# A change to a kernel

A Trainium2 kernel in raw Bass. Each change is traced through the code before it is run; then its result is given, and at the end why.

## The inputs

From the reference program:

~~~python
D_MODEL = 1024
BATCH = 1
SEQ = 512
DEPTH = 1
MOBA_HEADS = 8
MOBA_HEAD_DIM = 64
MOBA_BLOCK = 256
MOBA_TOPK = 3
MOBA_Q_CHUNK = 32
GLA_HEADS = 4
GLA_DK = D_MODEL // 2 // GLA_HEADS
GLA_DV = D_MODEL // GLA_HEADS
GLA_GATE_RANK = 16
GLA_GATE_TAU = 16.0
GLA_CHUNK = 64
T5_BUCKETS = 32
T5_MAX_DIST = 128
D_FF = 4 * D_MODEL
EPS = 1e-6
MOBA_WIDTH = MOBA_HEADS * MOBA_HEAD_DIM
GLA_K_WIDTH = GLA_HEADS * GLA_DK
GLA_V_WIDTH = GLA_HEADS * GLA_DV
IN_SPLIT_SIZES = (MOBA_WIDTH, MOBA_WIDTH, MOBA_WIDTH,
                  GLA_K_WIDTH, GLA_K_WIDTH, GLA_V_WIDTH, GLA_GATE_RANK, GLA_V_WIDTH,
                  D_MODEL, D_MODEL)
IN_SPLIT_POINTS = tuple(sum(IN_SPLIT_SIZES[:i + 1]) for i in range(len(IN_SPLIT_SIZES) - 1))
D_IN = sum(IN_SPLIT_SIZES)
DEPTH_2 = 2
FOX_HEADS = 8
FOX_HEAD_DIM = 64
FOX_WIDTH = FOX_HEADS * FOX_HEAD_DIM
RET_HEADS = 4
RET_HEAD_DIM = 128
RET_WIDTH = RET_HEADS * RET_HEAD_DIM
MIX_WIDTH = FOX_WIDTH + RET_WIDTH
D_FF_2 = 4 * D_MODEL
def setup_inputs(seed=0):
    out = dict(first_inputs(seed))
    for name, value in second_inputs(seed + 1).items():
        if name != "x":
            out[name + "_2"] = value
    return out
def setup_inputs(seed=0):
    import zlib
    import numpy as np
    out = dict(_drawn_inputs(seed))
    spreads = {}
    factors = {'moba_q_norm_g': 8.0,
     'moba_k_norm_g': 8.0,
     'gla_gate_bias': 3.581,
     'gla_out_norm_g': 3.25,
     'ret_gn_g_2': 8.0}
    for name, (base, spread) in spreads.items():
        noise = np.random.default_rng([zlib.crc32(name.encode()), seed]).standard_normal(out[name].shape)
        drawn = base * np.exp(spread * noise) if base else spread * noise
        out[name] = jnp.asarray(drawn.astype(out[name].dtype))
    for name, factor in factors.items():
        out[name] = (out[name] * factor).astype(out[name].dtype)
    return out
~~~

## The kernel

This version passes the check below. Parts that the changes do not touch are left out, as marked.

~~~python
from contextlib import ExitStack
import numpy as np
import concourse.bass as bass
from concourse import mybir
F32 = mybir.dt.float32
F32R = mybir.dt.float32r
U32 = mybir.dt.uint32
ALU = mybir.AluOpType
ACT = mybir.ActivationFunctionType
AX = mybir.AxisListType
KB = 1024
S = 512
# ... lines 13 to 48 left out
        self.handle, self.n, self.at = handle, 0, {}
    def up(self, *key, by=1):
        self.n += by
        if Signal.counting:
            assert key not in self.at, key
            self.at[key] = self.n
        assert self.at[key] == self.n, key
        return self.handle, by
# ... lines 57 to 66 left out
    def wait_ge(self, *events):
        most = {}
        for signal, value in events:
            if value > max(self.past.get(signal, 0), most.get(signal, 0)):
                most[signal] = value
        for signal, value in most.items():
            self.past[signal] = value
            self.e.wait_ge(signal.handle, value)
# ... lines 75 to 154 left out
        _, nk, ncol, o = self.slabs[n][part]
# ... lines 156 to 162 left out
class Walk:
    def __init__(self, weights, own, high=nothing, low=nothing, sums=nothing):
        self.weights, self.own = weights, own
        self.high, self.low, self.sums = high, low, sums
# ... lines 167 to 290 left out
    def thin(self, x, tile, evict):
        i, b = self.piece(), self.next_bank()
        for k in range(8):
            tile(i, b, k)
            self.tick()
        self.read_by[x] = i
        self.release(i)
        evict(i, b)
# ... lines 299 to 314 left out
    def tok(self, x, tile, evict):
        first = self.banks
# ... lines 317 to 331 left out
        for _ in range(n):
# ... lines 333 to 393 left out
def build(nc, xT, w_in, gate_up, w_bm, w_bg, w_out, w_up, w_down, w_in2, w_out2, w_ff1, w_ff2,
          consts, params, out, vrev, cneg):
    ctx = ExitStack()
    with ctx:
        base = -(-nc.sbuf_base // 64) * 64
        def at(name, off_kb, shape, dt=F32):
            return nc.alloc_sbuf_tensor_at(name, shape, dt, offset=base + int(off_kb * KB))
        def signal(name):
            return Signal(ctx.enter_context(nc.semaphore(name)))
        gemm, pe_attn, pe_gla, pe_ret, pe_sum = PE = [
            signal(f"s_pe_{n}") for n in ("gemm", "attention", "gla", "retention", "sum")]
        w_low, vec_x, vec_attn, vec_gla, vec_ret, vec_norm = DVE = [
            signal(f"s_dve_{n}") for n in ("weight_low", "tile", "attention", "gla", "retention", "norm")]
        w_high, act_x, act_attn, act_gla, act_ret, act_norm = SCA = [
# ... lines 408 to 412 left out
        prm_in, cst_in, cm2_in, oh_in, gup_in, xr_in = (
            signal(f"s_{n}_in") for n in ("prm", "cst", "cm2", "oh", "gup", "xr"))
# ... lines 415 to 436 left out
        ws += [at(f"wxs{i}", 115 + off, [128, 2, 4, 128]) for i, off in enumerate((54, 62, 84))]
        Phi, Plo = at("Phi", 48, [128, 8, S], F32R), at("Plo", 64, [128, 8, S], F32R)
        Qhi, Qlo = at("Qhi", 80, [128, 8, S], F32R), at("Qlo", 96, [128, 8, S], F32R)
# ... lines 440 to 446 stand in the diff
        gmask = at("gmask", g0 + 3.5, [128, 128], U32)
        stat = at("stat", g0 + 4, [128, 128])
        rcol = at("rcol", g0 + 4.5, [128, 16])
        rB = at("rB", g0 + 5, [128, S])
        tB = at("tB", g0 + 7, [128, S])
# ... lines 452 to 464 stand in the diff
        val = [at(f"val{i}", g0 + 14 + 2 * i, [128, S]) for i in range(2)]
        def pair_ring(name, off):
# ... lines 467 to 471 left out
        PT = [at(f"PT{i}", g0 + 66 + 6.5 * i, [128, 13, 128], F32R) for i in range(2)]
        ym = at("ym", g0 + 84, [128, 4, S])
# ... lines 474 to 480 stand in the diff
        Sst = at("Sst", g0 + 12, [128, 8, 256])
        b16 = at("b16", g0 + 20, [128, S])
        tm1 = at("tm1", g0 + 22, [128, S])
# ... lines 484 to 490 left out
        xr = at("xr", g0 + 60, [128, 8, S])
        rl = [at("rl0", g0 + 28, [128, S]), at("rl1", g0 + 30, [128, S])]
# ... lines 493 to 498 stand in the diff
        x_high, x_low = ([at(f"x{what}{m}", off, [128, 4, 256], F32R) for m, off in enumerate(offs, 1)] for what, offs in (
            ("h", (g0 + 36, g0 + 40, g0 + 44, g0 + 48)), ("l", (g0 + 70, g0 + 74, g0 + 92, 119))))
# ... lines 501 to 504 left out
        fpS = [at(f"x_pS{i}", g0 + 12 + 2 * i, [128, S]) for i in range(2)] + [rB, tB]
# ... lines 506 to 526 left out
        def decay(h):
            return dec[:, h - 1, :] if h else accq[:, :]
# ... lines 529 to 532 left out
        def tensor(e):
# ... lines 534 to 577 left out
            def product(F, g, p):
                def step(i, name, piece, b, k0, k):
# ... lines 580 to 585 left out
                    else:
                        m = {"Q5": 1, "Q6": 2, "Q7": 3, "Q4": 4}[name] - 1
                        on.wait_ge(vec_x["T low", F, m + 1])
# ... lines 589 to 612 left out
            class Attention:
# ... lines 614 to 616 left out
                def scores(self, n):
# ... lines 618 to 621 left out
                    on.wait_ge(vec_x["q low", a, h], dup[h // 2 % 2][h % 2]["low", a, h], *free[b])
# ... lines 623 to 634 left out
                def weigh(self, h):
                    a, o = self.a, banks[7][:, :]
                    on.wait_ge(vec_attn["low", a, 4 * h + 3], *self.values, *free[7])
# ... lines 638 to 647 left out
            t.then_inc(*pe_sum.up("idle"))
            def rms_mean(key, *events):
                on.wait_ge(*events, *free[4])
                e.matmul(banks[4][:, :], onec[:, :], accq[:, :], start=True, stop=True).then_inc(*pe_sum.up(*key))
                free[4] = [act_norm["rms ln", key[1]]]
            def first_scale():
# ... lines 654 to 656 left out
                t.then_inc(*pe_sum.up("rtok"))
                free[5] = [act_norm["rtok ln"]]
            moba = Heads(0)
            def qk_mean(m):
# ... lines 661 to 664 left out
                t = e.matmul(banks[b][:, :], blk, sq[m % 2][:, :], start=True, stop=True)
                t.then_inc(*pe_sum.up("qk", m))
# ... lines 667 to 677 left out
            P0 = tile(Phi, Plo, lambda k: [vec_x["P", 0, k]])
# ... lines 679 to 681 left out
            def first_biases():
                on.wait_ge(vec_x["t5col"], oh_in["in"])
                for b, c in ((6, 0), (7, 320)):
                    on.wait_ge(*free[b])
                    t = e.matmul(banks[b][:, 0:320], t5col[:, :], oh[:, c:c + 320], start=True, stop=True)
                    t.then_inc(*pe_sum.up("t5", b))
                    free[b] = [vec_x["rev", b]]
            w.after(4, first_biases)
            def ev_values(a):
                def evict(i, n, b):
                    free[b] = [vec_x["v low", a, n]]
                return evict
            w.tok("P", tile_tok(Phi, Plo, lambda k: [vec_x["P", 0, k]]), ev_values(0))
            w.beside.append(attention_order(w, moba, Attention(0, moba, vv, pS, PT, [vec_x["v low", 0, 3]])))
            w.pace = 0.42
            for what, j in MOBA_TILES:
                w.gemm("P", 8, P0, ev_val(j) if what == "val" else frees((vec_x, ("ev",))))
            for half in range(2):
                w.tok("P", tile_tok(Phi, Plo, lambda k: [vec_x["P", 0, k]]), frees((vec_x, ("ev",))))
# ... lines 701 to 714 stand in the diff
                for _ in range(5):
                    yield
                for hd in range(4):
# ... lines 718 to 726 left out
                    for i in range(3):
                        sl = slice(128 * i, 128 * i + 128)
                        t = e.transpose(banks[5][:, sl], kiv[:, sl], ident)
                    t.then_inc(*pe_gla.up("turned", hd))
                    free[5] = [act_gla["kd", hd]]
                    yield
                    yield
                    for n in range(3):
                        b = 5 - n % 2
                        on.wait_ge(act_gla["kd", hd], *free[b])
# ... lines 737 to 739 left out
                        free[b] = [vec_gla["state", hd, n] if n else act_gla["state", hd, 0]]
# ... lines 741 to 744 left out
                    for vh in range(2):
# ... lines 746 to 751 left out
                        for n in range(1, 4):
                            on.wait_ge(act_gla["state", hd, n - 1])
# ... lines 754 to 786 left out
                w.gemm("P", 8, tile(Phi, Plo, lambda k: [vec_x["P", 1, k]]), frees((vec_x, ("ev",))))
            for j in range(8):
                w.gemm("Q", 8, tile(Qhi, Qlo, lambda k: [vec_x["Q", "mixed", k]]), frees((vec_x, ("ev",))))
            def ff(F, first, begun, whole, P_):
# ... lines 791 to 813 left out
            P2 = tile(Phi, Plo, lambda k: [vec_x["P", 2, k]])
            w.two("P", P2, [frees((vec_x, ("up", 0)))] * 2,
                  between=lambda: rms_mean(("rms", 1), vec_norm["sum2", 7]))
            for j in ff(0, None, 2, 6, P2):
                pass
# ... lines 819 to 826 stand in the diff
                if j == 1:
                    w.beside.append(spaced([lambda: centre(N)], 3))
                    w.pace = 1.0
            def mean(N, hf, after_sum, rest=None):
                sl = HALVES[hf]
                on.wait_ge(vec_norm["acc", N, *after_sum], *free[4])
                t = e.matmul(banks[4][:, sl], onec[:, :], accq[:, sl], start=True, stop=rest is None)
                if rest is not None:
                    on.wait_ge(vec_x["late", N, rest, hf])
                    t = e.matmul(banks[4][:, sl], onec[:, :], H[:, rest, sl], start=False, stop=True)
                t.then_inc(*pe_sum.up("mean", N, hf))
                free[4] = [act_norm["mean", N, hf]]
            def scale(N, hf, after_squares, rest=None):
                sl = HALVES[hf]
                on.wait_ge(vec_norm["acc2", N, *after_squares], *free[5])
                t = e.matmul(banks[5][:, sl], onec[:, :], acc2[:, sl], start=True, stop=rest is None)
                if rest is not None:
                    on.wait_ge(act_norm["square", N, rest, hf])
                    t = e.matmul(banks[5][:, sl], onec[:, :], sq[rest % 2][:, sl], start=False, stop=True)
                t.then_inc(*pe_sum.up("scale", N, hf))
                free[5] = [vec_norm["variance", N, hf]]
            def last_three(N, F, nxt, last_wide=False):
                tail = [w.piece(1) for _ in range(3)]
                low = [w.next_bank() for _ in range(3)]
                high = [w.next_bank(), 6, 7]
                Q_ = tile(Qhi, Qlo, lambda k: [vec_x["hidden", F, 3, k] if N % 2 else vec_x["Q", "out", N, k]])
                def part(p, hf, ks):
                    b = (low, high)[hf][p]
# ... lines 855 to 889 left out
                    P_ = tile(Phi, Plo, lambda k: [vec_norm["low", N, k, hf]])
# ... lines 891 to 901 left out
                P_ = tile(Phi, Plo, lambda k: [vec_norm["low", N, k, 1]])
# ... lines 903 to 912 left out
                return tile(Phi, Plo, lambda k: [vec_norm["low", N, k, 0], vec_norm["low", N, k, 1]])
            P3 = tile(Phi, Plo, lambda k: [vec_x["P", 3, k]])
            for L in range(2):
# ... lines 916 to 941 left out
                w.thin("P", tile_thin(Phi, Plo, ready), lambda i, b: frees((vec_x, ("ev",)))(i, 0, b))
# ... lines 943 to 951 left out
                w.tok("P", tile_tok(Phi, Plo, ready), ev_values(a))
# ... lines 953 to 966 left out
                def ev_rv(i, n, b, L=L, centred=centred):
                    free[b] = [vec_ret["v", L, n]]
                    w.late[b] = n > 0
                    def centre():
# ... lines 971 to 976 left out
                w.tok("P", tile_tok(Phi, Plo, ready), ev_rv)
# ... lines 978 to 1053 left out
        def turns_over(a):
            return [vec_attn["y", a, 7], vec_attn["max", a, 31], pe_attn["weighed", a, 7], pe_attn["turned", a, 31]]
        def vector(e):
            on = Waits(e)
            def low(i, u, freed):
# ... lines 1059 to 1068 left out
                t.then_inc(*w_low.up("low", i))
# ... lines 1070 to 1074 left out
            h_over = [[] for _ in range(8)]
# ... lines 1076 to 1083 left out
            class Attention:
# ... lines 1085 to 1098 left out
                def turn(self, n):
# ... lines 1100 to 1103 left out
                    e.tensor_tensor(lo, src, hi.bitcast(F32), ALU.subtract).then_inc(*vec_attn.up("low", a, n))
# ... lines 1105 to 1109 left out
                def low(self, j):
                    N = 2 * self.a - 2
                    split_low(Qhi[:, j, :], Qlo[:, j, :], yf[:, :], act_x["Q", "out", N, j], ("Q", "out", N, j))
            def queries_low(a, heads, j, src, scale):
                heads.room(w, j)
                for h in (2 * j, 2 * j + 1):
# ... lines 1116 to 1119 left out
                    t.then_inc(*vec_x.up("q low", a, h))
                heads.made[j] += 1
            def keys_low(a, heads, j, src):
                heads.room(w, j)
                for h in (2 * j, 2 * j + 1):
# ... lines 1125 to 1127 left out
                    t = e.tensor_tensor(kl[r, :], src[r, :], kh[r, :].bitcast(F32), ALU.subtract)
                    t.then_inc(*vec_x.up("k low", a, h))
                heads.made[j] += 1
            def ev_values(a, vv_, scale=None):
                def evict(i, n, b):
# ... lines 1133 to 1135 left out
                    t = e.scalar_tensor_tensor(out=lo, in0=o8, scalar=scale(n) if scale else 1.0, in1=hi.bitcast(F32),
                                               op0=ALU.mult, op1=ALU.subtract)
                    t.then_inc(*vec_x.up("v low", a, n))
                return evict
            e.memset(ones[:, :], 1.0).then_inc(*vec_norm.up("ones"))
            e.memset(onec[:, :], 1.0 / 1024).then_inc(*vec_norm.up("onec"))
            e.memset(onev[:, :], 1.0 / 256).then_inc(*vec_norm.up("onev"))
            e.memset(rB[:, :], 1.0).then_inc(*vec_norm.up("idle"))
# ... lines 1144 to 1150 left out
            for k in range(11):
                if k < 8:
                    split_low(Phi[:, k, :], Plo[:, k, :], H[:, k, :], act_x["P", 0, k], ("P", 0, k),
# ... lines 1154 to 1156 left out
                if k == 3:
                    on.wait_ge(act_norm["first", 0])
                    e.tensor_copy(accq[:, :], sq[0][:, :]).then_inc(*vec_norm.up("sum", 0))
                elif k > 3:
                    on.wait_ge(act_norm["first", k - 3], vec_norm["sum", k - 4])
                    t = e.tensor_tensor(accq[:, :], accq[:, :], sq[(k - 3) % 2][:, :], ALU.add)
                    t.then_inc(*vec_norm.up("sum", k - 3))
            on.wait_ge(cm2_in["in"])
# ... lines 1165 to 1170 stand in the diff
                    w.settle()
                else:
                    w.next_bank()
                w.owed.append(lambda: qk_scaled(m))
                w.after(2, w.settle)
            def qk_scaled(m):
# ... lines 1177 to 1179 left out
                t = e.scalar_tensor_tensor(out=v[:, :], in0=v[:, :], scalar=gain, in1=s[:, :], op0=ALU.mult, op1=ALU.mult)
# ... lines 1181 to 1185 left out
            def ev_val(m):
                def evict(i, c, b):
                    on.wait_ge(gemm["tile", i, c], act_norm["rms", 0], act_norm["first", 7], vec_norm["sum", 7])
                    if m > 1:
                        on.wait_ge(vec_x["k low" if m % 2 else "q low", 0, 2 * (m // 2 - 1) + 1])
                    t = e.tensor_tensor(val[m % 2][:, :], banks[b][:, :], rB[:, :], ALU.mult)
# ... lines 1192 to 1194 left out
            def ev_scaled(dst, *events):
                todo = iter(dst)
                def evict(i, c, b):
                    on.wait_ge(gemm["tile", i, c], act_norm["rms", 0], *events)
                    e.tensor_tensor(next(todo), banks[b][:, :], rB[:, :], ALU.mult).then_inc(*vec_x.up("ev", i, c))
# ... lines 1200 to 1202 left out
            def first_biases():
                for b, c in ((6, 0), (7, 320)):
                    on.wait_ge(pe_sum["t5", b])
# ... lines 1206 to 1217 left out
            for half in range(2):
                def ev_gv(i, n, b, half=half):
                    on.wait_ge(gemm["tile", i, n], act_norm["rtok"])
                    t = e.tensor_scalar(gv[:, n, 512 * half:512 * half + 512], banks[b][:, :], rtok[:, n:n + 1],
                                        None, ALU.mult)
# ... lines 1223 to 1225 left out
            def ev_thin(dst, *events):
                def evict(i, b):
                    m = weights.width(i)
                    on.wait_ge(gemm["tile", i, 0], *events)
                    e.tensor_copy(dst, banks[b][32:32 + m, :]).then_inc(*vec_x.up("thin", i))
                    on.wait_ge(vec_x["thin", i])
# ... lines 1232 to 1239 stand in the diff
            e.memset(rst[:, 0:S:64], 0.0).then_inc(*vec_gla.up("rst"))
            e.memset(AT[:, :, :], 0.0).then_inc(*vec_gla.up("AT"))
            def gates(hd):
                qd, kt = gqk[:, hd, :], gqk[:, 4 + hd, :]
                gd = gst[:, 8 * (hd % 2):8 * (hd % 2) + 3]
                on.wait_ge(act_gla["ln", "gate", hd], *([vec_gla["q", hd - 1]] if hd else []))
# ... lines 1246 to 1248 left out
                e.tensor_tensor(tm1[:, :], tm2[:, :], tm1[:, :], ALU.subtract).then_inc(*vec_gla.up("log", hd))
                yield
                on.wait_ge(vec_gla["log", hd], vec_gla["rst"], *([vec_gla["q", hd - 1]] if hd else []))
                t = e.tensor_tensor_scan(b16[:, :], rst[:, :], tm1[:, :], 0.0, ALU.mult, ALU.add)
                t.then_inc(*vec_gla.up("scan", hd))
                first, second = (bass.AP(tensor=b16[:, :].tensor, offset=o, ap=[[S, 128], [128, 3]]) for o in (128 + 63, 127))
                on.wait_ge(vec_gla["scan", hd], *([act_gla["e", hd - 1]] if hd else []))
                e.tensor_tensor(gd, first, second, ALU.add).then_inc(*vec_gla.up("g", hd))
                half = bass.AP(tensor=b16[:, :].tensor, offset=0, ap=[[S, 128], [128, 4], [1, 64]])
                end = bass.AP(tensor=b16[:, :].tensor, offset=63, ap=[[S, 128], [128, 4], [0, 64]])
                to = tm1[:, :].rearrange("p (n a c) -> p n a c", a=2, c=64)
                e.tensor_tensor(to[:, :, 0, :], half, end, ALU.subtract).then_inc(*vec_gla.up("x first", hd))
# ... lines 1261 to 1263 left out
                on.wait_ge(act_gla["p", hd], gqk_over[hd])
                t = e.scalar_tensor_tensor(out=qd, in0=qd, scalar=float(128 ** -0.5), in1=tm2[:, :],
                                           op0=ALU.mult, op1=ALU.mult)
                t.then_inc(*vec_gla.up("q", hd))
# ... lines 1268 to 1274 stand in the diff
                for _ in range(5):
                    yield
                gmb = bass.AP(tensor=gmask[:, :].tensor, offset=0, ap=[[128, 128], [0, 4], [1, 128]])
                for hd in range(4):
                    following = gates(hd + 1) if hd < 3 else iter(())
                    before = [pe_gla["o", hd - 1, 1]] if hd else []
                    on.wait_ge(pe_gla["scores", hd], vec_gla["AT"], vec_x["gmask"], *before)
# ... lines 1282 to 1285 left out
                    for n in range(3):
                        b = 5 - n % 2
                        if n:
                            on.wait_ge(pe_gla["state", hd, n], act_gla["state", hd, n - 1])
# ... lines 1290 to 1303 left out
                    on.wait_ge(act_gla["square", hd, 0], act_gla["square", hd, 1])
# ... lines 1305 to 1307 left out
                    on.wait_ge(act_gla["scale", hd], vec_gla["o", hd, 1])
                    for vh in range(2):
                        o = on_[:, 2 * hd + vh, :]
                        t = e.scalar_tensor_tensor(out=o, in0=o, scalar=prm[:, V_GO + vh:V_GO + vh + 1], in1=sq[0][:, :],
                                                   op0=ALU.mult, op1=ALU.mult)
# ... lines 1313 to 1325 left out
            def gate_output(j):
                s = sq[j % 2]
                on.wait_ge(act_gla["go", j], go_over[j])
                e.tensor_tensor(s[:, :], go[:, j, :], s[:, :], ALU.mult).then_inc(*vec_gla.up("silu", j))
                on.wait_ge(vec_gla["silu", j], vec_gla["on", 3, 1])
                e.tensor_tensor(go[:, j, :], on_[:, j, :], s[:, :], ALU.mult).then_inc(*vec_gla.up("gated", j))
# ... lines 1332 to 1343 left out
            def ev_bm(i, c, b):
                j = next(mixed)
                on.wait_ge(gemm["tile", i, c], act_gla["gm", j])
# ... lines 1347 to 1352 left out
            for j in range(8):
                def ev_bg(i, c, b, j=j):
                    on.wait_ge(gemm["tile", i, c], act_gla["gh", j])
# ... lines 1356 to 1361 left out
            for j in range(8):
                def ev_out(i, c, b, j=j):
                    on.wait_ge(gemm["tile", i, c], xr_in["in"], vec_x["Q", "mixed", j])
                    e.tensor_tensor(H[:, j, :], banks[b][:, :], xr[:, j, :], ALU.add).then_inc(*vec_x.up("ev", i, c))
# ... lines 1366 to 1370 left out
                if j == 0:
                    e.tensor_copy(accq[:, :], sq[0][:, :]).then_inc(*vec_norm.up("sum2", 0))
# ... lines 1373 to 1396 left out
            def x_sum_low(F, m):
# ... lines 1398 to 1400 left out
                t.then_inc(*vec_x.up("T low", F, m))
            def combined(F, g, p):
                key = (F, g, p)
                def after(i, name, b):
                    o = banks[b][:, 0:256]
                    second = rl[1][:, 256:512]
                    if name == "Q6":
                        on.wait_ge(gemm["product", i, name], act_x["q1", F, g, p])
                        e.tensor_tensor(uu, q1s, o, ALU.subtract).then_inc(*vec_x.up("U", *key))
                    if name == "Q5":
                        before = (F, g, 2 * p - 1) if p else (F, g - 1, 7)
                        on.wait_ge(gemm["product", i, name], vec_x["U", F, g, p], act_x["square", *before])
                        e.tensor_tensor(second, o, uu, ALU.add).then_inc(*vec_x.up("V", *key))
                    if name == "Q7":
                        on.wait_ge(gemm["product", i, name], vec_x["V", F, g, p])
                        e.tensor_tensor(second, o, second, ALU.subtract).then_inc(*vec_x.up("c22", *key))
                    if name == "Q3":
                        before = (F, g, 2 * p - 2) if p else (F, g - 1, 6)
                        on.wait_ge(gemm["product", i, name], act_x["square", *before])
                        e.tensor_tensor(rl[0][:, 256:512], o, uu, ALU.add).then_inc(*vec_x.up("c12", *key))
                    if name == "Q4":
                        on.wait_ge(gemm["product", i, name])
                        e.tensor_tensor(rl[1][:, 0:256], o, uu, ALU.subtract).then_inc(*vec_x.up("c21", *key))
# ... lines 1424 to 1428 left out
            def ff(F, first, begun, whole):
                for g in range(4):
# ... lines 1431 to 1441 left out
                    for j in range(whole if g == 3 else 8):
                        if g == 3 and j == 0 and whole == 6:
                            w.narrow()
                        w.gemm("Q", 8, nothing, ev_down(j, first if g == 0 else None),
# ... lines 1446 to 1450 left out
            def ev_down(j, scale=None, *events):
                def evict(i, c, b):
                    on.wait_ge(gemm["tile", i, c], *h_over[j])
                    if scale:
                        t = e.scalar_tensor_tensor(out=H[:, j, :], in0=H[:, j, :], scalar=scale, in1=banks[b][:, :],
                                                   op0=ALU.mult, op1=ALU.add)
                    else:
                        t = e.tensor_tensor(H[:, j, :], H[:, j, :], banks[b][:, :], ALU.add)
                    t.then_inc(*vec_x.up("ev", i, c))
                    h_over[j] = [vec_x["ev", i, c]]
# ... lines 1461 to 1464 left out
            for j in ff(0, None, 2, 6):
                split_low(Phi[:, j, :], Plo[:, j, :], H[:, j, :], act_x["P", 3, j], ("P", 3, j))
            for j in (6, 7):
                w.gemm("Q", 8, nothing, ev_down(j))
                split_low(Phi[:, j, :], Plo[:, j, :], H[:, j, :], act_x["P", 3, j], ("P", 3, j))
            squared = []
# ... lines 1471 to 1480 stand in the diff
                for k in DEVIATE.get(j, ()):
                    deviate(N, k, None)
            def deviate(N, k, hf, add=True):
                sl = WHOLE if hf is None else HALVES[hf]
                on.wait_ge(*h_over[k], act_norm["centre", N])
                t = e.tensor_tensor(d8[:, k, sl], H[:, k, sl], cB[:, sl], ALU.subtract)
# ... lines 1487 to 1500 left out
            def late(N, j, hf, summed, add):
                sl = HALVES[hf]
                if summed:
                    before = (j - 1, hf) if j > 5 else (7, 0) if hf else (4,)
                    on.wait_ge(vec_x["late", N, j, hf], vec_norm["acc", N, *before])
                    t = e.tensor_tensor(accq[:, sl], accq[:, sl], H[:, j, sl], ALU.add)
                    t.then_inc(*vec_norm.up("acc", N, j, hf))
                deviate(N, j, hf, add)
            def last_three(N, F, scale, nxt, last_wide=False):
# ... lines 1510 to 1512 left out
                def part(p, hf, summed=True, add=True):
                    j, sl, b = 5 + p, HALVES[hf], (low_, high_)[hf][p]
                    on.wait_ge(gemm["half", tail[p], hf], *h_over[j])
                    if scale:
                        t = e.scalar_tensor_tensor(out=H[:, j, sl], in0=H[:, j, sl], scalar=scale, in1=banks[b][:, sl],
# ... lines 1518 to 1526 left out
                def mean(hf):
                    sl = HALVES[hf]
                    on.wait_ge(act_norm["mean", N, hf], act_norm["centre", N])
                    e.tensor_tensor(qB[:, sl], muB[:, sl], cB[:, sl], ALU.subtract).then_inc(*vec_norm.up("q", N, hf))
                def minus(hf, *ks):
                    sl = HALVES[hf]
                    for k in ks:
                        on.wait_ge(act_norm["mean", N, hf], *h_over[k],
# ... lines 1535 to 1537 left out
                def variance(hf):
                    sl = HALVES[hf]
                    on.wait_ge(pe_sum["scale", N, hf], act_norm["q", N, hf])
# ... lines 1541 to 1548 left out
                def lows(hf, *ks):
                    sl = HALVES[hf]
                    for k in ks:
                        on.wait_ge(act_norm["high", N, k, hf])
                        t = e.tensor_tensor(Plo[:, k, sl], H[:, k, sl], Phi[:, k, sl].bitcast(F32), ALU.subtract)
                        t.then_inc(*vec_norm.up("low", N, k, hf))
# ... lines 1555 to 1640 left out
            for L in range(2):
# ... lines 1642 to 1662 left out
                e.tensor_tensor(lsg, lsb, lsg, ALU.subtract).then_inc(*vec_attn.up("log", L))
# ... lines 1664 to 1668 left out
                e.tensor_scalar(lsb, cs[:, :], -1.0, None, ALU.mult).then_inc(*vec_attn.up("cneg", L))
# ... lines 1670 to 1708 left out
                def ev_rv(i, n, b, L=L, centred=centred):
                    o = banks[b].rearrange("p (h d) -> p h d", h=4)
                    w.late[b] = n > 0
                    def centre():
# ... lines 1713 to 1809 left out
        def scalar(e):
            on = Waits(e)
            def high(i, u, freed):
# ... lines 1813 to 1818 left out
                e.activation(hi, src, ACT.Copy).then_inc(*w_high.up(i))
            e.dma_start(prm[:, :], params).then_inc(*prm_in.up("in", by=16))
            e.dma_start(cst[:, :], consts[:, 0:256]).then_inc(*cst_in.up("in", by=16))
            e.dma_start(cm2[:, :], consts[:, 256:512]).then_inc(*cm2_in.up("in", by=16))
            e.dma_start(oh[:, :], consts[0:33, C_OH:C_OH + 640]).then_inc(*oh_in.up("in", by=16))
            e.dma_start(gup[:, :], gate_up).then_inc(*gup_in.up("in", by=16))
# ... lines 1825 to 1827 left out
            h_over = [[] for _ in range(8)]
# ... lines 1829 to 1835 left out
            class Attention:
# ... lines 1837 to 1850 left out
                def turn(self, n):
# ... lines 1852 to 1855 left out
                    e.activation(hi, src, ACT.Copy).then_inc(*act_attn.up("high", a, n))
                def end(self, h):
# ... lines 1858 to 1861 left out
                    e.activation(dst, banks[7][64:128, :], ACT.Copy).then_inc(*act_attn.up("y", a, h))
                def low(self, j):
# ... lines 1864 to 1873 left out
            def keys_high(a, heads, j, src, *events):
                heads.room(w, j)
                for h in (2 * j, 2 * j + 1):
                    kh, r = tiles_of(a, h)[1], hp(h)
                    on.wait_ge(*events, *([pe_attn["scores", a, 8 * j - 9]] if j > 1 else []))
                    e.activation(kh[r, :], src[r, :], ACT.Copy).then_inc(*act_x.up("k high", a, h))
# ... lines 1880 to 1888 left out
            for k in range(11):
# ... lines 1890 to 1895 left out
                if k >= 0:
                    on.wait_ge(x_in[k // 2]["in"], *([vec_norm["sum", k - 2]] if k > 1 else []))
                    e.activation(sq[k % 2][:, :], H[:, k, :], ACT.Square).then_inc(*act_norm.up("first", k))
            def rms_scale(n, *events):
                on.wait_ge(pe_sum["rms", n], vec_norm["consts"], *log_over)
# ... lines 1901 to 1903 left out
                e.activation(rB[:, :], tB[:, :], ACT.Exp, scale=-0.5).then_inc(*act_norm.up("rms", n))
                log_over[:] = [act_norm["rms", n]]
            def first_scale():
                rms_scale(0, pe_sum["idle"])
                on.wait_ge(pe_sum["rtok"])
# ... lines 1909 to 1912 left out
            x_over = [act_norm["first", 7], vec_norm["sum", 7], vec_x["P", 0, 7]]
# ... lines 1914 to 1923 left out
            def qk_scaled(m, b):
                on.wait_ge(pe_sum["qk", m], *log_over)
# ... lines 1926 to 1938 left out
            w.tok("P", nothing, ev_values(0, vv, lambda n: rtok[:, n:n + 1], act_norm["rtok"]))
            w.beside.append(attention_order(w, moba, Attention(
                0, pS, PT, [vrev_out["out"], vec_x["gmask"], vec_x["maskf"]], [])))
# ... lines 1942 to 1951 stand in the diff
                t = e.activation(tm1[:, :], banks[4][:, :], ACT.Abs, bias=prm[:, V_GB + hd:V_GB + hd + 1])
                t.then_inc(*act_gla.up("abs", hd))
                on.wait_ge(act_gla["abs", hd])
                e.activation(tm1[:, :], tm1[:, :], ACT.Exp, scale=-1.0).then_inc(*act_gla.up("exp", hd))
                on.wait_ge(act_gla["exp", hd])
                e.activation(tm1[:, :], tm1[:, :], ACT.Ln, bias=1.0).then_inc(*act_gla.up("ln", "gate", hd))
# ... lines 1958 to 1960 left out
                e.activation(tm2[:, :], tm1[:, :], ACT.Exp, scale=1.0 / 16).then_inc(*act_gla.up("p", hd))
                on.wait_ge(*([pe_gla["turned", hd - 1]] if hd else []))
                e.activation(kiv[:, :], tm1[:, :], ACT.Exp, scale=-1.0 / 16).then_inc(*act_gla.up("n", hd))
# ... lines 1964 to 1970 stand in the diff
                for _ in range(5):
                    yield
                for hd in range(4):
                    ge = gst[:, 8 * (hd % 2) + 4:8 * (hd % 2) + 7]
                    following = gates(hd + 1) if hd < 3 else iter(())
                    before = [pe_gla["o", hd - 1, 1]] if hd else []
                    on.wait_ge(pe_gla["turned", hd], *([act_gla["state", hd - 1, 2]] if hd else []))
                    t = e.activation(kdT[:, 0:3, :], banks[5][:, 0:384].rearrange("p (i d) -> p i d", i=3), ACT.Copy)
                    t.then_inc(*act_gla.up("kd", hd))
                    yield
                    yield
                    for n in range(3):
                        src = Sst[:, 4 + n, :] if n else banks[5][:, 0:256]
                        on.wait_ge(vec_gla["state", hd, n] if n else pe_gla["state", hd, 0], act_gla["e", hd], *before)
                        t = e.activation(Sst[:, n + 1, :], src, ACT.Copy, scale=ge[:, n:n + 1])
                        t.then_inc(*act_gla.up("state", hd, n))
# ... lines 1987 to 1990 left out
                    for vh in range(2):
                        on.wait_ge(vec_gla["o", hd, vh], *([vec_gla["on", hd - 1, 1]] if hd else []))
                        t = e.activation(sq[vh][:, :], on_[:, 2 * hd + vh, :], ACT.Square)
                        t.then_inc(*act_gla.up("square", hd, vh))
# ... lines 1995 to 2000 left out
                    e.activation(tB[:, :], banks[5][:, :], ACT.Ln, bias=epsc).then_inc(*act_gla.up("ln", hd))
                    on.wait_ge(act_gla["ln", hd])
                    e.activation(sq[0][:, :], tB[:, :], ACT.Exp, scale=-0.5).then_inc(*act_gla.up("scale", hd))
                    log_over[:] = [act_gla["scale", hd]]
# ... lines 2005 to 2009 left out
                w.gemm("P", 8, nothing, lambda i, c, b: tiles.append(vec_x["ev", i, c]))
# ... lines 2011 to 2015 left out
            def gate_output(j):
                on.wait_ge(go_over[j], vec_gla["gated", j - 2] if j > 1 else vec_gla["on", 3, 1])
                e.activation(sq[j % 2][:, :], go[:, j, :], ACT.Sigmoid).then_inc(*act_gla.up("go", j))
            def sigmoid(x, j, key, event):
                on.wait_ge(event)
                e.activation(x[:, j, :], x[:, j, :], ACT.Sigmoid).then_inc(*act_gla.up(key, j))
# ... lines 2022 to 2039 left out
            for j in range(8):
# ... lines 2041 to 2044 left out
                on.wait_ge(*h_over[j], vec_norm["sum2", j - 2] if j > 1 else vec_gla["gated", 6 + j])
                e.activation(sq[j % 2][:, :], H[:, j, :], ACT.Square).then_inc(*act_norm.up("second", j))
            def ev_up(F, g, j):
                def evict(i, c, b):
                    began = (g, j) < (0, 2)
                    before = (F, g, j - 2) if j > 1 else (F, g - 1, j + 6)
                    if F:
                        on.wait_ge(gemm["tile", i, c], *(over("hidden", F) if began else [act_x["square", *before]]))
# ... lines 2053 to 2066 left out
            def combined(F, g, p):
                before = [(F, g, 2 * p + h - 2) if p else (F, g - 1, 6 + h) for h in range(2)]
                key = (F, g, p)
                def squared(h):
                    j = 2 * p + h
                    on.wait_ge(act_x["relu", F, g, j], act_x["hidden", *before[h]], vec_x["hidden", *before[h]])
                    e.activation(fq2[h][:, :], rl[h][:, :], ACT.Square).then_inc(*act_x.up("square", F, g, j))
                    split_high("Q", Qhi[:, j, :], fq2[h][:, :], ("hidden", F, g, j), act_x["square", F, g, j])
                def after(i, name, b):
                    o = banks[b][:, 0:256]
                    if name == "Q1":
# ... lines 2078 to 2080 left out
                        e.activation(q1s, o, ACT.Copy).then_inc(*act_x.up("q1", *key))
                    if name == "Q2":
                        on.wait_ge(gemm["product", i, name], act_x["square", *before[0]])
# ... lines 2084 to 2118 left out
            for j in ff(0, 2, 6):
                split_high("P", Phi[:, j, :], H[:, j, :], ("P", 3, j), *h_over[j])
            for j in (6, 7):
                w.gemm("Q", 8, nothing, ev_down(j))
# ... lines 2123 to 2129 stand in the diff
                    w.beside.append(spaced([lambda: centre(N)], 3))
                    w.pace = 1.0
                for k in DEVIATE.get(j, ()):
                    deviate(N, k, None)
            def deviate(N, k, hf):
                sl = WHOLE if hf is None else HALVES[hf]
                before = {3: (1, None), 4: (2, None), 5: (7, 0) if hf else (3, None),
                          6: (6, 0) if hf else (4, None), 7: (5, hf)}
                on.wait_ge(vec_norm["deviation", N, k, hf],
                           *([vec_norm["acc2", N, *before[k]]] if k > 2 else over("norm", N)))
                e.activation((sq[k % 2] if k else acc2)[:, sl], d8[:, k, sl], ACT.Square).then_inc(
                    *act_norm.up("square", N, k, hf))
            def last_three(N, F, nxt, last_wide=False):
# ... lines 2143 to 2150 left out
                def mean(hf):
                    sl = HALVES[hf]
                    on.wait_ge(pe_sum["mean", N, hf])
                    e.activation(muB[:, sl], banks[4][:, sl], ACT.Copy).then_inc(*act_norm.up("mean", N, hf))
                    on.wait_ge(vec_norm["q", N, hf])
                    e.activation(qB[:, sl], qB[:, sl], ACT.Square).then_inc(*act_norm.up("q", N, hf))
                def scale(hf):
# ... lines 2158 to 2161 left out
                    t = e.activation(rB[:, sl], tB[:, sl], ACT.Exp, scale=-0.5)
# ... lines 2163 to 2224 left out
            for L in range(2):
# ... lines 2226 to 2268 left out
                def ev_rv(i, n, b, centred=centred):
                    w.late[b] = n > 0
                    def centre():
# ... lines 2272 to 2291 left out
                def retention(L=L, made=made, centred=centred, begun=begun, normed=normed, fox_over=fox_over):
                    begun.append(True)
                    norm = iter(())
                    for h in range(4):
# ... lines 2296 to 2307 left out
                        e.activation(yr[:, h, :], banks[6][:, :], ACT.Copy).then_inc(*act_ret.up("o", L, h))
# ... lines 2309 to 2320 left out
                for j in range(4):
                    def ev_rg(i, c, b, j=j, rg_over=rg_over, fox_over=fox_over):
                        on.wait_ge(gemm["tile", i, c], *fox_over)
                        e.activation(rg[:, j, :], banks[b][:, :], ACT.Copy).then_inc(*act_x.up("ev", i, c))
# ... lines 2325 to 2350 left out
        def gpsimd(e):
# ... lines 2352 to 2370 left out
            def duplicate(a, j, *events):
                for h in (2 * j, 2 * j + 1):
# ... lines 2373 to 2376 left out
                    on.wait_ge(vec_x["k low", a, h])
                    e.dma_start(kl[other, :], kl[r, :]).then_inc(*s.up("low", a, h, by=16))
# ... lines 2379 to 2425 left out
        def sync(e):
# ... lines 2427 to 2429 left out
            def load_x(k):
                e.dma_start(H[:, 2 * k:2 * k + 2, :], xv[:, 2 * k:2 * k + 2, :]).then_inc(*x_in[k].up("in", by=16))
            for n, slab in enumerate(weights.slabs):
# ... lines 2433 to 2445 left out
                for L in range(2):
                    if n == weights.layers[L] + 4:
                        on.wait_ge(act_norm["final", 1, 7, 1] if L else vec_x["P", 3, 7])
                        e.dma_start(parking, H[:, :, :]).then_inc(*parked.up("out", L, by=16))
# ... lines 2450 to 2452 left out
                        on.wait_ge(pe_sum["mean", 1, 1] if L else pe_sum["rms", 1])
                        e.dma_start(accq[:, :], consts[:, C_DEC:C_DEC + S]).then_inc(*dec0_in.up("in", L, by=16))
                    if n == weights.layers[L] + 16:
                        on.wait_ge(vec_x["Q", "out", 2 * L, 3], vec_x["rot", L, 7], *turns_over(1 + L))
                        e.dma_start(dec[:, :, :], consts[:, C_DEC + S:C_DEC + 4 * S].rearrange(
                            "p (a t) -> p a t", a=3)).then_inc(*dec_in.up("in", L, by=16))
                        e.dma_start(H[:, :, :], parking).then_inc(*back_in.up("in", L, by=16))
            for k0, n, hf in ((0, 4, 0), (4, 4, 0), (0, 2, 1), (2, 2, 1), (4, 2, 1), (6, 2, 1)):
                sl = HALVES[hf]
                on.wait_ge(*((vec_norm if (k, hf) == (6, 1) else act_norm)["final", 3, k, hf] for k in range(k0, k0 + n)))
                e.dma_start(ov[:, k0:k0 + n, sl], H[:, k0:k0 + n, sl]).then_inc(*stored.up(k0, hf, by=16))
# ... lines 2464 to 2498 left out
    for at, name in ((V_MQ, "moba_q_norm_g"), (V_MK, "moba_k_norm_g")):
# ... lines 2500 to 2503 left out
    for at, name in ((V_LN1G, "ln1_g_2"), (V_LN1B, "ln1_b_2"), (V_LN2G, "ln2_g_2"), (V_LN2B, "ln2_b_2")):
# ... lines 2505 to 2527 left out
~~~

## The check

Each version is built for the chip and then run in the instruction-level simulator with its race detector on. The run must end, and the outputs must be finite and agree with the reference within bounds. A version can fail by a data race, a semaphore race, a deadlock, NaN or inf, wrong values, a read of memory that it has not written, or a refusal by the build. The simulator fills memory that was never written with NaN and refuses most reads of bytes that still belong to an earlier tile.

## Change 1, to the kernel above

~~~diff
--- before.py
+++ after.py
@@ -440,7 +440,7 @@
         g0 = 112
         cst = at("cst", g0, [128, 256])
         ones = at("ones", g0 + 1, [128, 128])
-        onec = at("onec", g0 + 1.5, [128, 128])
+        onecr = at("onec", g0 + 1.5, [128, 128], F32R)
         onev = at("onev", g0 + 2, [128, 128])
         prm = at("prm", g0 + 2.5, [128, V_END])
         maskf = at("maskf", g0 + 3, [128, 128])
@@ -452,13 +452,13 @@
         accq = at("accq", g0 + 9, [128, S])
         g0 -= 1
         H = at("H", g0 + 12, [128, 8, S])
-        ident, blk = cst[:, 0:128], cst[:, 128:256]
+        ident, blk, onec = cst[:, 0:128], cst[:, 128:256], onecr[:, :].bitcast(F32)
         epsc, eps5, rtok, mqs = rcol[:, 8:9], rcol[:, 9:10], rcol[:, 0:4], rcol[:, 10:11]
         nm, sm, ri = stat[:, 0:32], stat[:, 32:64], stat[:, 64:96]
         banks = [ctx.enter_context(nc.psum_tensor(f"ps{i}", [128, 512], F32)) for i in range(8)]
         cm2 = at("cm2", g0 + 73, [128, 256])
         oh = at("oh", g0 + 66, [33, 640])
-        gup = at("gup", g0 + 92, [16, 512])
+        gup3, gup = at("gup3", g0 + 92, [80, 512], F32R), at("gup", g0 + 94, [16, 512])
         sq = [at("sq0", g0 + 80, [128, S]), at("sq1", g0 + 82, [128, S])]
         t5col = at("t5col", g0 + 72, [33, 128])
         Eb = [at(f"E{i}", g0 + 10 + 2 * i, [128, S]) for i in range(2)]
@@ -474,7 +474,7 @@
         gqk = at("gqk", 80, [128, 8, S])
         gv = at("gv", 96, [128, 4, 1024])
         rev = at("rev", g0 + 69, [128, 640])
-        glow = at("glow", g0 + 94, [16, 512])
+        glow3 = at("glow3", g0 + 94, [80, 512], F32R)
         go = at("go", g0 + 28, [128, 8, S])
         gm = at("gm", g0 + 44, [128, 8, S])
         on_ = at("on", g0 + 60, [128, 8, S])
@@ -493,6 +493,7 @@
         fq2 = [at("f0", g0 + 32, [128, S]), at("f1", g0 + 34, [128, S])]
         d8 = at("d8", g0 + 36, [128, 8, S])
         acc2 = at("acc2", g0 + 70, [128, S])
+        first = at("first", g0 + 70, [128, S], F32R)
         cB = at("cB", g0 + 72, [128, S])
         muB = at("muB", g0 + 74, [128, S])
         qB = at("qB", g0 + 52, [128, S])
@@ -701,14 +702,14 @@
             w.finish()
             w.thin("P", tile_thin(Phi, Plo, lambda k: [vec_x["P", 0, k]]), lambda i, b: frees((vec_x, ("ev",)))(i, 0, b))
             def gates(hd):
-                on.wait_ge(gup_in["in"], vec_gla["low"], *free[4])
-                t = e.matmul(banks[4][:, :], gup[:, 128 * hd:128 * hd + 128], glow[:, :], start=True, stop=True)
+                on.wait_ge(act_gla["gup"], vec_gla["gup low"], act_gla["low"], vec_gla["low low"], *free[4])
+                t = e.matmul(banks[4][:, :], gup3[:, 128 * hd:128 * hd + 128], glow3[:, :], start=True, stop=True)
                 t.then_inc(*pe_gla.up("gate", hd))
                 free[4] = [vec_gla["z", hd]]
                 yield
                 yield
             def gla():
-                for _ in range(2):
+                for _ in range(4):
                     yield
                 for _ in gates(0):
                     yield
@@ -819,8 +820,8 @@
             for j in (6, 7):
                 w.gemm("Q", 8, tile(Qhi, Qlo, lambda k: [vec_x["hidden", 0, 3, k]]), frees((vec_x, ("ev",))))
             def centre(N):
-                on.wait_ge(vec_norm["acc", N, 1], *free[4])
-                t = e.matmul(banks[4][:, :], onec[:, :], accq[:, :], start=True, stop=True)
+                on.wait_ge(vec_norm["acc", N, 0], *free[4])
+                t = e.matmul(banks[4][:, :], onecr[:, :], first[:, :], start=True, stop=True)
                 t.then_inc(*pe_sum.up("centre", N))
                 free[4] = [act_norm["centre", N]]
             def norm_tile(N, j):
@@ -1165,6 +1166,7 @@
             e.tensor_copy(maskf[:, :], cm2[:, 128:256]).then_inc(*vec_x.up("maskf"))
             e.tensor_copy(gmask[:, :], cm2[:, 0:128]).then_inc(*vec_x.up("gmask"))
             e.tensor_scalar(mqs, prm[:, V_MQ:V_MQ + 1], 0.125, None, ALU.mult).then_inc(*vec_x.up("mqs"))
+            e.memset(gup3[:, :].bitcast(F32), 0.0).then_inc(*vec_gla.up("gup zero"))
             moba = Heads(0)
             def qk_mean(m):
                 if m < 2:
@@ -1232,8 +1234,17 @@
                     e.tensor_tensor(dst, dst, banks[b][0:m, :], ALU.add).then_inc(*vec_x.up("ev", i, 0))
                     on.wait_ge(vec_x["ev", i, 0])
                 return evict
-            w.thin("P", nothing, ev_thin(glow[:, :]))
-            e.tensor_tensor(glow[:, :], glow[:, :], rB[0:16, :], ALU.mult).then_inc(*vec_gla.up("low"))
+            on.wait_ge(act_gla["gup"])
+            t = e.tensor_tensor(gup3[32:48, :], gup[:, :], gup3[0:16, :].bitcast(F32), ALU.subtract)
+            t.then_inc(*vec_gla.up("gup low"))
+            on.wait_ge(vec_gla["gup low"])
+            e.memset(glow3[:, :].bitcast(F32), 0.0).then_inc(*vec_gla.up("low zero"))
+            glow = tm1[0:16, :]
+            w.thin("P", nothing, ev_thin(glow, *turns_over(0)))
+            e.tensor_tensor(glow, glow, rB[0:16, :], ALU.mult).then_inc(*vec_gla.up("low"))
+            on.wait_ge(act_gla["low"])
+            t = e.tensor_tensor(glow3[64:80, :], glow, glow3[0:16, :].bitcast(F32), ALU.subtract)
+            t.then_inc(*vec_gla.up("low low"))
             on.wait_ge(*turns_over(0))
             e.memset(rst[:, :], 1.0).then_inc(*vec_gla.up("ones"))
             on.wait_ge(vec_gla["ones"])
@@ -1268,7 +1279,7 @@
                 on.wait_ge(act_gla["n", hd], gqk_over[4 + hd])
                 e.tensor_tensor(kiv[:, :], kiv[:, :], kt, ALU.mult).then_inc(*vec_gla.up("k", hd))
             def gla():
-                for _ in range(2):
+                for _ in range(4):
                     yield
                 for _ in gates(0):
                     yield
@@ -1471,10 +1482,11 @@
             def norm_tile(N, j):
                 if j == 0:
                     on.wait_ge(*h_over[0], *over("norm", N))
-                    e.tensor_copy(accq[:, :], H[:, 0, :]).then_inc(*vec_norm.up("acc", N, 0))
+                    e.tensor_copy(first[:, :], H[:, 0, :]).then_inc(*vec_norm.up("acc", N, 0))
                 else:
-                    on.wait_ge(*h_over[j], vec_norm["acc", N, j - 1], *([pe_sum["centre", N]] if j > 1 else []))
-                    e.tensor_tensor(accq[:, :], accq[:, :], H[:, j, :], ALU.add).then_inc(*vec_norm.up("acc", N, j))
+                    before = accq[:, :] if j > 1 else H[:, 0, :]
+                    on.wait_ge(*h_over[j], *([vec_norm["acc", N, j - 1]] if j > 1 else h_over[0]))
+                    e.tensor_tensor(accq[:, :], before, H[:, j, :], ALU.add).then_inc(*vec_norm.up("acc", N, j))
                 if j == 1:
                     w.beside.append(spaced([nothing], 3))
                     w.pace = 1.0
@@ -1942,10 +1954,16 @@
             w.pace = 0.42
             for what, j in MOBA_TILES:
                 w.gemm("P", 8, nothing, ev_val(j) if what == "val" else nothing)
+            on.wait_ge(gup_in["in"], vec_gla["gup zero"])
+            e.activation(gup3[0:16, :], gup[:, :], ACT.Copy).then_inc(*act_gla.up("gup first"))
+            e.activation(gup3[64:80, :], gup[:, :], ACT.Copy).then_inc(*act_gla.up("gup"))
             for half in range(2):
                 w.tok("P", nothing, nothing)
             w.finish()
             w.thin("P", nothing, nothing)
+            on.wait_ge(vec_gla["low"])
+            e.activation(glow3[0:16, :], tm1[0:16, :], ACT.Copy).then_inc(*act_gla.up("low first"))
+            e.activation(glow3[32:48, :], tm1[0:16, :], ACT.Copy).then_inc(*act_gla.up("low"))
             def gates(hd):
                 gd, ge = gst[:, 8 * (hd % 2):8 * (hd % 2) + 3], gst[:, 8 * (hd % 2) + 4:8 * (hd % 2) + 7]
                 on.wait_ge(pe_gla["gate", hd], *([act_gla["n", hd - 1]] if hd else [vec_gla["AT"]]))
@@ -1964,7 +1982,7 @@
                 on.wait_ge(vec_gla["g", hd], *([pe_gla["o", hd - 1, 1]] if hd > 1 else []))
                 e.activation(ge, gd, ACT.Exp, scale=1.0 / 16).then_inc(*act_gla.up("e", hd))
             def gla():
-                for _ in range(2):
+                for _ in range(4):
                     yield
                 for _ in gates(0):
                     yield
@@ -2123,7 +2141,7 @@
                 split_high("P", Phi[:, j, :], H[:, j, :], ("P", 3, j), *h_over[j])
             def centre(N):
                 on.wait_ge(pe_sum["centre", N], *over("norm", N))
-                t = e.activation(cB[:, :], banks[4][:, :], ACT.Copy, scale=4.0)
+                t = e.activation(cB[:, :], banks[4][:, :], ACT.Copy, scale=8.0)
                 t.then_inc(*act_norm.up("centre", N))
             def norm_tile(N, j):
                 if j == 1:
~~~

### Trace

1. Hunks in order.
- `onec` becomes `onecr` (F32R); the name `onec` is now its F32 bitcast view.
- `gup3` [80,512] F32R takes g0+92; `gup` moves to g0+94.
- `glow3` [80,512] F32R at g0+94 replaces `glow`.
- `first` [128,S] F32R at g0+70, the bytes of `acc2`.
- PE `gates`: 80-row matmul `gup3` × `glow3` into bank 4, four new waits; `gla` yields 4.
- PE `centre`: `onecr` × `first`, waits `vec_norm["acc",N,0]`.
- DVE: memset `gup3`; "gup low"; memset `glow3`; thin result into `tm1[0:16]`; "low low"; yields 4.
- DVE `norm_tile`: j=0 writes `first`; j=1 adds H0+H1; the `pe_sum["centre",N]` wait goes.
- ACT: two copies into `gup3`, two into `glow3`; yields 4; `centre` scale 8.

2. Addresses, with g0 = 111 after `g0 -= 1`. `gup3` holds 512×4 B = 2 KiB at [203,205). `gup` and `glow3` share [205,207). Before the change `gup` and `glow` filled the same two ranges, so the footprint is unchanged. `tm1` is [133,135). `first` and `acc2` are [181,183). `onecr` stays at 113.5.

3. Is `gup3` complete before PE reads it? "gup zero" clears rows 0–79. ACT waits `gup_in["in"], vec_gla["gup zero"]`, then writes rows 0:16 and 64:80. DVE waits `act_gla["gup"]` (count 2, covering "gup first") and writes rows 32:48 = gup − high. PE waits `act_gla["gup"]` and `vec_gla["gup low"]`; "gup zero" has a lower count on the same semaphore. Closed.

4. Does `glow3` overwrite `gup` while it is read? The readers are two ACT copies and "gup low". The memset follows `on.wait_ge(act_gla["gup"])` and `on.wait_ge(vec_gla["gup low"])`, so both are finished. The DMA write is ordered through ACT's `gup_in` wait. ACT's writes to `glow3` wait `vec_gla["low"]`, counted after "low zero". DVE's write to rows 64:80 follows `on.wait_ge(act_gla["low"])`, which follows "low", which follows "low zero". Ordered transitively.

5. Arithmetic of the gate product. Rows 0:16 give gup_hi·glow_hi, rows 32:48 give gup_lo·glow_hi, rows 64:80 give gup_hi·glow_lo. Rows 16:32 and 48:64 are 0×0. Only lo·lo is dropped. K = 80 from partition 0 for both operands, M = 128, N = 512 fills bank 4 exactly.

6. Partition legality. "gup low" reads `gup[0:16]` and `gup3[0:16]`, both from partition 0, and writes at 32. "low low" reads `tm1[0:16]` and `glow3[0:16]`, both from 0, and writes at 64. The Trainium skill, "VectorE: DVE Perf Modes", has the compiler refuse two SBUF inputs with different start partitions; here they agree. Outputs start on quadrant boundaries 32 and 64.

7. `tm1` as the thin buffer. It overlaps `Sst`? No: `Sst` is [123,131), `b16` [131,133). It lies inside `H` [123,139), where `val` and other attention tiles alias. `ev_thin(glow, *turns_over(0))` puts the end of attention 0 before the first write. The next writer is ACT's `Abs` into `tm1`, which for hd=0 waits `pe_gla["gate",0]`; that matmul waits `act_gla["low"]` and `vec_gla["low low"]`, the last readers. Closed by those two waits.

8. Deadlock? DVE waits `act_gla["gup"]` after its `w.finish()`; ACT issues those copies before its `tok` calls, needing only a DMA and an early memset. ACT waits `vec_gla["low"]` after its thin piece; DVE reaches it after the thin gemm and `turns_over(0)`, all issued before. DVE then waits `act_gla["low"]`, ACT's next instruction pair. The yield count is 4 on all three engines. No cycle forms.

9. `centre`. Before: (H0+H1)/1024 summed over 256 features, ×4 gives their mean. Now 128 features, ×8 gives theirs. `cB` is only a shift: `qB = muB − cB` is squared and used against the sum of squared deviations. Any value near the mean serves.

10. `first` against `acc2`. DVE writes `first` after `*over("norm", N)`. PE reads after `vec_norm["acc",N,0]`. ACT writes `acc2` at k=0 after `vec_norm["deviation",N,0,None]`, which waits `act_norm["centre",N]`, which waits `pe_sum["centre",N]`. The read finishes first. For later N, the old readers of `acc2` lie behind `over("norm", N)`, whose lines are left out.

11. Removed waits in `norm_tile`. `pe_sum["centre",N]` protected `accq` from PE's read; PE no longer reads it there. At j=1 the wait on "acc",N,0 goes, and `accq` is first written here. It follows j=0's `over("norm", N)` wait in DVE program order, so earlier readers stay covered. H0 is read after `h_over[0]`. At j=2..4 the wait on "acc",N,j−1 remains.

12. Who writes the bytes that float32r matmuls read? `gup3` and `glow3` data rows are written as F32R by ACT or DVE, and `first` by a `tensor_copy` with F32R output. `onecr` is different. Its only writer is the unchanged `e.memset(onec[:, :], 1.0 / 1024)`; `onec[:, :]` is now an F32 view, so the output is float32. The matmul `e.matmul(banks[4][:, :], onecr[:, :], first[:, :])` reads it as float32r. The padding rows of `gup3` and `glow3` are likewise written only by `memset(...bitcast(F32), 0.0)`.

13. Is that a refusal? Every printed float32r operand (`Phi`, `Plo`, `x_high`) is produced by an instruction with F32R output, and their bitcasts occur only on reads. The Trainium skill, "DMA: Bandwidth & Descriptors", treats a float32r destination as always a cast, so the two types differ on write. Whether the build refuses an F32-typed memset feeding a float32r matmul, the Trainium skill does not say. The values 0 and 2^-10 have trivial mantissas, so no rounding can change the result. The risk is confined to the build.

14. `gup3` range [203,205): the early memset now covers 80 partitions rather than 16. Printed neighbours: `ym` is [195,203), ending exactly there; `x_low` at g0+92 belongs to the later feed-forward, after the gates. Tiles in lines 467–471 are left out. `glow3`'s memset comes after `w.finish()` but before the `turns_over(0)` wait; no printed attention tile lies at [205,207).

15. Weighing. No printed line shows a race, a cycle, an unwritten read or a wrong value. The open point is the F32-typed memsets under float32r operands, a possible build refusal that the printed lines do not decide. The riskiest new access is the `glow3` memset over `gup`, closed by `on.wait_ge(vec_gla["gup low"])`. The forecast is a pass, with a refusal as the likeliest alternative.

Verdict before the run: it passes the check (chance of passing: 66 in 100).

### Result

The version passed the check. It also gave the right result on a Trainium2 chip.

## Why change 1 passed

A near version read memory that it had not written, or went out of bounds:

~~~text
RuntimeError: Attempt to read data for sbuf tensor onecr_79 (id: 36) accessed memory that's potentially conflicting with
  - onec_78 (line 400, 
~~~

From that version to this one:

~~~diff
--- before.py
+++ after.py
@@ -441,6 +441,5 @@
         cst = at("cst", g0, [128, 256])
         ones = at("ones", g0 + 1, [128, 128])
-        onec = at("onec", g0 + 1.5, [128, 128])
-        onecr = at("onecr", g0 + 1.5, [128, 128], F32R)
+        onecr = at("onec", g0 + 1.5, [128, 128], F32R)
         onev = at("onev", g0 + 2, [128, 128])
         prm = at("prm", g0 + 2.5, [128, V_END])
@@ -454,5 +453,5 @@
         g0 -= 1
         H = at("H", g0 + 12, [128, 8, S])
-        ident, blk = cst[:, 0:128], cst[:, 128:256]
+        ident, blk, onec = cst[:, 0:128], cst[:, 128:256], onecr[:, :].bitcast(F32)
         epsc, eps5, rtok, mqs = rcol[:, 8:9], rcol[:, 9:10], rcol[:, 0:4], rcol[:, 10:11]
         nm, sm, ri = stat[:, 0:32], stat[:, 32:64], stat[:, 64:96]
~~~

The change holds because every new read is made under the name that wrote the bytes. The weakest place was the constant of the `centre` matmul. In the near version `onec` and `onecr` were two tensors at g0+1.5; `e.memset(onec[:, :], 1.0 / 1024)` wrote under `onec`, so a read of `onecr` met bytes owned by another tensor. The message names that pair, `onecr_79` against `onec_78`; the reader is likely `e.matmul(banks[4][:, :], onecr[:, :], first[:, :], ...)`, the one printed matmul that takes `onecr`. Here `onec = onecr[:, :].bitcast(F32)` is a view of a single tensor, so the memset and both kinds of read share an owner. The rule comes from the message and the check's description: most reads of bytes that still belong to another tile are refused. On a chip the near version's bytes would likely be right (not run).

The two remaining overlays follow the same rule. `glow3` over `gup` is claimed by its own memset after `on.wait_ge(vec_gla["gup low"])`, the last read of `gup`. `first` over `acc2` is written by `tensor_copy` before PE reads it, and `acc2` is rewritten only behind `pe_sum["centre", N]`, through `act_norm["centre", N]` and the deviation. Dropping lo·lo in the 80-row gate product only lowers precision, and `cB` is a shift corrected through `qB`.

The trace in hindsight. Step 12 found that the memset reaches `onecr` through the F32 view, but took it as a dtype risk, never as the ownership question the near version failed on. Step 13's doubt is settled: the build accepted F32 memsets under float32r operands, and the chip result was right.

Step 13 is unsupported in "Every printed float32r operand (`Phi`, `Plo`, `x_high`) is produced by an instruction with F32R output": no writer of `x_high` is printed. Addresses recount correctly: [203,205), [205,207), [133,135), [181,183). Step 2 is false in "the footprint is unchanged" beyond the bytes per partition: `gup` and `glow` had 16 partitions, `gup3` and `glow3` have 80. Step 14's "rather than 16" is loose too: the memset of `gup3` is new, and the 16 partitions before it were those of `gup` itself.

Steps 7, 8, 10, 11 and 14 rested on left-out lines (attention tiles, walk order, `over("norm", N)`); the simulator run found no race or deadlock there.

To carry over. When a change reads existing bytes under a second dtype, check whether the new name is a bitcast view of the written tensor or a separate allocation at the same offset; the simulator refuses most reads of the latter until it has been written under its own name.
